# A change to a kernel

A Trainium2 kernel in raw Bass. Each change is traced through the code before it is run; then its result is given, and at the end why.

## The inputs

From the reference program:

~~~python
D_MODEL = 1024
BATCH = 1
SEQ = 1024
DEPTH = 1
GRID_W = 64
CTX_LEN = 256
H_A = 8
KV_A = 2
G_A = H_A // KV_A
DH_A = 64
WINDOW = 128
BLOCK = 128
BAND = BLOCK + 2 * WINDOW
H_B = 8
NOPE_B = 64
ROPE_B = 32
V_B = 64
Q_RANK = 384
KV_RANK = 256
MLA_SCALE = (NOPE_B + ROPE_B) ** -0.5
W_QA = H_A * DH_A
W_KA = KV_A * DH_A
W_VA = KV_A * DH_A
IN_WIDTHS = (W_QA, W_KA, W_VA, Q_RANK, KV_RANK, ROPE_B)
IN_DIM = sum(IN_WIDTHS)
SPLIT_POINTS = tuple(int(v) for v in np.cumsum(IN_WIDTHS)[:-1])
MIX_DIM = H_A * DH_A + H_B * V_B
N_EXPERTS = 16
CAP_FACTOR = 2
D_FF = 512
ROPE_BASE = 10000.0
EPS = 1e-6
CHUNK = 64
GDN_HEADS = 4
GDN_DK = 128
GDN_DV = 128
GDN_CONV = 4
ATT_HEADS = 8
ATT_DH = 64
ATT_BAND = 9
REL_CLIP = 128
D_FF_2 = 2816
FFN_CONV = 3
KEY_A = GDN_HEADS * GDN_DK
VAL_A = GDN_HEADS * GDN_DV
WIDTH_B = ATT_HEADS * ATT_DH
IN_SIZES = (KEY_A, KEY_A, VAL_A, VAL_A, GDN_HEADS, GDN_HEADS,
            WIDTH_B, WIDTH_B, WIDTH_B, D_MODEL, D_MODEL)
D_IN = sum(IN_SIZES)
def setup_inputs(seed=0):
    out = dict(first_inputs(seed))
    for name, value in second_inputs(seed + 1).items():
        if name != "x":
            out[name + "_2"] = value
    return out
def setup_inputs(seed=0):
    import zlib
    import numpy as np
    out = dict(_drawn_inputs(seed))
    spreads = {}
    factors = {'ctx': 2.696,
     'b_mod': 6.66,
     'norm_attn': 8.0,
     'norm_ffn': 6.896,
     'sink': 8.0,
     'q_norm': 8.0,
     'kv_norm': 8.0,
     'w_q_up': 2.856,
     'norm_mix_w_2': 4.714,
     'gdn_norm_w_2': 7.558,
     'norm_ffn_w_2': 13.36,
     'conv_ffn_b_2': 14.256,
     'norm_final_w_2': 7.48,
     'rel_bias_2': 3.419}
    for name, (base, spread) in spreads.items():
        noise = np.random.default_rng([zlib.crc32(name.encode()), seed]).standard_normal(out[name].shape)
        drawn = base * np.exp(spread * noise) if base else spread * noise
        out[name] = __import__('jax').numpy.asarray(drawn.astype(out[name].dtype))
    for name, factor in factors.items():
        out[name] = (out[name] * factor).astype(out[name].dtype)
    return out
~~~

## The kernel

This version passes the check below. Parts that the changes do not touch are left out, as marked.

~~~python
import numpy as np
import concourse.bass as bass
from concourse import mybir
F32 = mybir.dt.float32
BF16 = mybir.dt.bfloat16
U32 = mybir.dt.uint32
I32 = mybir.dt.int32
ALU = mybir.AluOpType
ACT = mybir.ActivationFunctionType
AX = mybir.AxisListType
P = 128
D = 1024
KD = D // P
SEQ, CTX = 1024, 256
NT, NC = SEQ // P, CTX // P
NK = NT + NC
BANK = 512
# ... lines 18 to 20 left out
HB, NOPE, ROPE, VB_ = 8, 64, 32, 64
# ... lines 22 to 24 left out
W_Q, W_K, W_V, W_CKV, W_KR, W_CQ = 0, 512, 640, 768, 1024, 1056
W_IN = 1440
NE, CAP, FF = 16, 128, 512
KF = FF // P
GH, GDK = 4, 128
CHUNK = 64
HS, DS = 8, 64
LEAD = 512
# ... lines 33 to 35 left out
    def __init__(self, eng, sem):
        self.eng, self.sem, self.n = eng, sem, 0
# ... lines 38 to 46 left out
    def __init__(self, nc):
        self.nc = nc
        self.ps = nc.alloc_psum_tensor("banks", [P, 8 * BANK], F32)
        self.base = -(-nc.sbuf_base // 64) * 64
        self.words = (nc.sbuf_usable_end - self.base) // 32 * 8
        self.mine = []
    def sem(self, name):
        self.mine.append(self.nc.alloc_semaphore(name))
        return self.mine[-1]
# ... lines 56 to 61 left out
    def area(self, name, at, *shape, dtype=F32, parts=P):
        n = int(np.prod(shape)) * (2 if dtype == BF16 else 4) // 4
        assert at + n <= self.words, (name, at, n, self.words)
        return self.nc.alloc_sbuf_tensor_at(name, [parts, *shape], dtype, offset=self.base + 4 * at)
    def bank(self, b, n=BANK):
        return self.ps[:, BANK * b:BANK * b + n]
# ... lines 68 to 82 left out
        def _(act):
            for i in range(0, len(groups), 2):
                pieces, target, scale, shift = groups[i]
                act.wait_ge(tp, i + 1)
                src = c.ps[0:target.shape[0], BANK * (i % 8):BANK * (i % 8) + P * len(pieces)]
                nc.scalar.activation(target, src, ACT.Identity, scale=1.0 if scale is None else scale,
                                     bias=0.0 if shift is None else shift).then_inc(by_act, 1)
# ... lines 90 to 104 left out
        last = nc.tensor.matmul(out[32 * (q % 4):32 * (q % 4) + 32, :], silu[:, q, :], w[:, q, :], start=q < 4, stop=q >= 4, skip_group_check=True)
# ... lines 106 to 109 left out
    cleared, silu, sums, copied, columns, link, scales = (c.sem(f"mod_{s}") for s in ("cleared", "silu", "sums", "copied", "columns", "link", "scales"))
    squared, rooted, inverted, normed, turned, by_act, by_dve = (
        c.sem(f"rows_{s}") for s in ("squared", "rooted", "inverted", "normed", "turned", "by_act", "by_dve"))
# ... lines 113 to 191 left out
def project_in(c, k, d, x, junk, slab, part):
# ... lines 193 to 195 left out
    mm, vec, copied, sq, scaled, sd, rs, link, turn = (c.sem(f"in_{s}") for s in
                                                       ("product", "rotated", "copied", "squares", "scaled", "root", "recip", "banks", "link"))
    squared, rooted, inverted, normed, turned, by_act, by_dve = (
        c.sem(f"late_rows_{s}") for s in ("squared", "rooted", "inverted", "normed", "turned", "by_act", "by_dve"))
    SET = 4 * BANK
# ... lines 201 to 318 left out
            def turned_out(slot):
                i = 2 * slot + 1
                dve.wait_ge(turned, i + 1)
                scale, shift = factors(i)
                nc.vector.tensor_scalar(target(i), bank_of(i), scale, shift, ALU.mult, ALU.add).then_inc(by_dve, 1)
# ... lines 324 to 363 left out
            def turned_out(slot):
                i = 2 * slot
                act.wait_ge(turned, i + 1)
                scale, shift = factors(i)
                nc.scalar.activation(target(i), bank_of(i), ACT.Identity, scale=scale, bias=shift).then_inc(by_act, 1)
# ... lines 369 to 401 left out
def project_up(c, k, d, which):
    nc = c.nc
    mm, act_done, vec, kr, link = (c.sem(f"up{which}_{s}") for s in ("product", "copied", "rotated", "shared", "link"))
# ... lines 405 to 458 left out
            def _(pool):
                src = k.kr_key[:, :, :].unsqueeze(2).to_broadcast([P, NK, HB, ROPE])
                for t in range(n):
                    nc.gpsimd.tensor_copy(k.b_tok[:, t, :, NOPE:QKB], src[:, t]).then_inc(kr, 1)
                pool.wait_ge(kr, n)
class Pair:
    def __init__(self, q, keys, values, out, masks=(), sink=None, bias=None):
        self.q, self.keys, self.values, self.out = q, keys, values, out
        self.masks, self.sink, self.bias = masks, sink, bias
        self.tiles = len(values[0])
def attend_pairs(c, k, name, pairs, bufs, bias_in=None, before=None):
    nc = c.nc
    scored, apart, negmax, exped, sunk, inverted, evened, turned, out_act, out_dve, mixed, taken, link = (
        c.sem(f"{name}_{s}") for s in ("scored", "apart", "negmax", "exped", "sunk", "inverted", "evened", "turned", "out_act", "out_dve",
                                       "mixed", "taken", "link"))
    prob, probT, col, pre = bufs
    n = len(pairs)
    TURN, SET = 6, 3
# ... lines 477 to 487 left out
    def scores(u, e, a, m):
        at = SET * BANK * (u % 2) + e * second(u) + a
        return c.ps[:, at:at + m]
    def both(u):
        at = SET * BANK * (u % 2)
# ... lines 493 to 503 left out
    def product(v):
        return c.bank(TURN + use_of_product[v] % 2, P)
    def turn_bank(g, m):
        at = BANK * (TURN + use_of_piece[g] % 2)
        return c.ps[:, at:at + m]
# ... lines 509 to 511 left out
    with nc.Block(no_gpsimd_drain=True) as block:
# ... lines 513 to 515 left out
        def _(pe):
            def turn(s, part):
# ... lines 518 to 526 left out
            for s in range(-2, n + 1):
                u = s + 2
                if u < n:
# ... lines 530 to 533 left out
                    for e, a, key in pair.keys:
# ... lines 535 to 538 left out
                        last = nc.tensor.matmul(scores(u, e, a, m), pair.q[e], key, start=bank not in begun, stop=True,
                                                skip_group_check=True)
# ... lines 541 to 544 left out
                    for e, a, mask in pair.masks:
                        last = nc.tensor.matmul(scores(u, e, a, P), k.ident_bf[:, :], mask, start=False, stop=True,
                                                skip_group_check=True)
# ... lines 548 to 550 left out
                if s >= 1:
# ... lines 552 to 559 left out
                    tiles = pairs[v].tiles
# ... lines 561 to 577 left out
        def _(dve):
            step = Chain(dve, link)
            def inverse(v):
                st = col[:, v % 4]
# ... lines 582 to 586 left out
            for s in range(-2, n + 1):
                u = s + 2
                if u < n:
                    pair, st = pairs[u], col[:, u % 4]
                    dve.wait_ge(scored, u + 1)
                    if u >= 4:
                        dve.wait_ge(evened, 2 * (u - 3))
                    if pre is None:
                        step(nc.vector.reduce_max(st[:, 0, :], both(u), AX.X, negate=True))
                        step(nc.vector.scalar_tensor_tensor(st[:, 1, :], pair.sink, -1.0, st[:, 0, :], ALU.mult, ALU.min))
                        nc.vector.tensor_tensor(st[:, 3, :], pair.sink, st[:, 1, :], ALU.add).then_inc(negmax, 1)
                    else:
                        if u == 0:
                            dve.wait_ge(bias_in, 16)
                        if u >= 2:
                            dve.wait_ge(exped, 2 * (u - 1))
                        m = P * pair.tiles
                        for e in range(2):
                            step.put(nc.vector.tensor_tensor_reduce(out=pre[:, u % 2, e, 0:m], in0=scores(u, e, 0, m), in1=pair.bias[e],
                                                                    scale=1.0, scalar=NEG, op0=ALU.add, op1=ALU.max,
                                                                    accum_out=st[:, 0, e:e + 1]))
                        step.wait()
                        nc.vector.tensor_scalar(st[:, 1, :], st[:, 0, :], -1.0, None, ALU.mult).then_inc(negmax, 1)
# ... lines 610 to 613 left out
                if s >= 1:
                    v = s - 1
                    dve.wait_ge(mixed, v + 1)
                    nc.vector.tensor_copy(pairs[v].out, product(v)).then_inc(taken, 1)
# ... lines 618 to 620 left out
        def _(pool):
            for s, pair in enumerate(pairs):
                m = P * pair.tiles
                pool.wait_ge(inverted, s + 1)
                for e in range(2):
                    nc.gpsimd.tensor_tensor(prob[:, s % 3, e, 0:m], prob[:, s % 3, e, 0:m], col[:, s % 4, 0, e:e + 1].to_broadcast([P, m]),
                                            ALU.mult).then_inc(evened, 1)
        @block.scalar
        def _(act):
            for s in range(-2, n):
                if s >= 0:
                    piece_out(act, s, 0, lambda o, i: nc.scalar.activation(o, i, ACT.Identity), out_act)
                u = s + 2
                if u < n:
                    pair, st = pairs[u], col[:, u % 4]
                    act.wait_ge(negmax, u + 1)
                    if pair.sink is not None:
                        nc.scalar.activation(st[:, 4, :], st[:, 3, :], ACT.Exp).then_inc(sunk, 1)
                    if u >= 3:
                        act.wait_ge(turned, of_pair[u - 3][-1] + 1)
                    m = P * pair.tiles
# ... lines 642 to 770 stand in the diff
    F = k.F
    x_all, later_x = c.area("x_all", F, 4, D), c.area("x_later", F + 36096, 6, D)
    k.hT = c.area("hT", F + 10240, KD, SEQ)
    k.hcT = c.area("hcT", F + 18432, KD, CTX)
    k.w_in = [c.area(f"w_in{i}", F + 20480 + 4096 * i, KD, n) for i, n in enumerate((512, 512, W_IN - 1024))]
    k.junk = k.tmp
    k.w_in_in = [c.sem(f"w_in_in{i}") for i in range(3)]
    k.w_out_in = [c.kept_sem(f"w_out_in{i}") for i in range(2)]
    k.late_in = c.sem("late_constants_in")
    k.tile_in = [c.kept_sem(f"tile_in{t}") for t in range(NK)]
    k.up_in = {"q": c.sem("w_q_up_in"), "kv": c.sem("w_kv_up_in")}
    first_rows(c, k, d, x_all, later_x, c.area("wmod_ring", F + 32000, 3, KD, BANK), c.area("mod_parts", F + 44288, 4, BANK))
    k.qk_tok = c.area("qk_tok", F, NK, 640)
    k.lat_tok = c.area("lat_tok", F + 33024, NK, 640)
    k.kr_key = c.area("kr_key", F + 6400, NK, ROPE)
    k.v_a = c.area("v_a", F + 6720, NK, 128)
    k.raw = c.area("raw", F + 8000, 2, 928)
    k.lstat = c.area("lstat", F + 9856, 3, NK, 2)
# ... lines 789 to 810 left out
    k.OT = c.area("OT", F + 38832, KD, SEQ)
    bufs = (c.area("prob", F + 30464, 3, 2, 5 * P), c.area("probT", F + 34304, 2, 10 * P), c.area("softmax_columns", F + 36864, 4, 5, 2), None)
# ... lines 813 to 816 left out
    for j in range(4):
        for qt in range(NT):
# ... lines 819 to 822 left out
            if m == 3 * P:
                keys = [(0, 2 * BANK // 2, band[0][:, 2 * P:3 * P]), (1, CTX, band[1]), (0, 0, ctx[0]), (1, P, ctx[1][:, P:CTX]),
                        (0, CTX, band[0][:, 0:2 * P]), (1, 0, ctx[1][:, 0:P])]
            else:
                keys = [(0, 0, ctx[0]), (1, 0, ctx[1]), (0, CTX, band[0]), (1, CTX, band[1])]
            masks = []
            for e in range(2):
                if lo < qt:
                    masks.append((e, CTX, k.mask_prev[:, :]))
                if hi > qt:
                    masks.append((e, CTX + P * (hi - lo), k.mask_next[:, :]))
            tiles = [0, 1] + [NC + t for t in range(lo, hi + 1)]
            pairs.append(Pair([k.qT_a[64 * e:64 * e + 64, j, P * qt:P * qt + P] for e in range(2)], keys,
                              [[k.v_a[:, t, 64 * e:64 * e + 64] for t in tiles] for e in range(2)],
                              k.OT[:, j, P * qt:P * qt + P], masks,
                              k.sink[:, :].rearrange("p (e j) -> p j e", e=2)[:, j, :]))
    attend_pairs(c, k, "window", pairs, bufs, before=up_weights)
    k.b_tok = c.area("b_tok", F + 6720, NK, HB, QKB)
    k.qT_b = c.area("qT_b", F + 30464, HB, SEQ, parts=QKB)
    project_up(c, k, d, "q")
    groups = [([k.b_tok[:, t, h, :] for t in g(t0)], k.qT_b[:, h, P * t0:P * t0 + BANK], QKB ** -0.5, None)
              for t0 in (0, 4) for h in range(HB)]
    transpose_groups(c, "turn_qb", groups, k.ident)
    k.v_b = c.area("v_b", F + 14400, NK, 512)
    project_up(c, k, d, "kv")
    k.kT_b = c.area("kT_b", F + 19520, HB, NK * P, parts=QKB)
# ... lines 849 to 862 stand in the diff
        c.sem(f"mix_{s}") for s in ("product", "gated", "summed", "squared", "rooted", "inverted", "normed", "turned", "h_by_act", "h_by_dve",
                                    "logits"))
    shifted, exped, soft, lists, ranked, listed, link = (
        c.sem(f"route_{s}") for s in ("shifted", "exped", "soft", "lists", "ranked", "listed", "link"))
    xn_out, y_out, router_in = [c.sem(f"xn_out{i}") for i in range(4)], c.sem("x1_out"), c.sem("router_in")
    x1, xn, h2T, junk, stat = k.x1, k.xn, k.h2T, k.junk, k.stat
    aff, affT, vals, idxs, idxf, rev, cols, sel = k.route
    wg, wu, wd = k.expert_w
    rated, rows_out = c.sem("route_rated"), c.sem("route_rows_out")
    slab_in, slab_summed, slab_out, gate_made, gate_out = (c.sem(f"gate_f_{s}") for s in ("slab_in", "summed", "copied", "made", "out"))
# ... lines 873 to 875 left out
    with nc.Block(no_gpsimd_drain=True) as block:
        @block.sync
        def _(sp):
            for t in range(NT):
                sp.dma_start(x1[:, t, :], d["x"][0, P * t:P * t + P, :]).then_inc(k.tile_in[t], 16)
            sp.dma_start(k.w_out[1][:, :, :], d["w_out"][1]).then_inc(k.w_out_in[1], 16)
# ... lines 882 to 906 left out
        def _(pe):
            def mix(half, t):
                i = NT * half + t
                if i >= 4:
                    pe.wait_ge(gated, i - 3)
                for q in range(KD):
                    last = nc.tensor.matmul(c.bank(i % 4), k.OT[:, q, P * t:P * t + P], k.w_out[half][:, q, :], start=q == 0, stop=q == KD - 1)
                last.then_inc(product, 1)
            def turn(t):
                pe.wait_ge(normed, t + 1)
                if t:
                    pe.wait_ge(h_by_act, t)
                    pe.wait_ge(h_by_dve, t)
                for q in range(KD):
                    last = nc.tensor.transpose(c.ps[:, 4 * BANK + P * q:4 * BANK + P * q + P], xn[:, t % 4, P * q:P * q + P], k.ident[:, :])
                last.then_inc(turned, 1)
# ... lines 923 to 933 left out
            def pick(t):
                pe.wait_ge(rows_out, t + 1)
                nc.tensor.matmul(c.bank(6 + t // 4)[:, NE * (t % 4):NE * (t % 4) + NE], k.rated[:, t % 2, :], k.pick16[:, :], start=True, stop=True,
                                 skip_group_check=True).then_inc(logits, 1)
# ... lines 938 to 969 left out
        def _(act):
            def turned_out(t):
                act.wait_ge(turned, t + 1)
                if t >= 2:
                    act.wait_ge(rated, t - 1)
                for q in range(4):
                    last = nc.scalar.activation(h2T[:, t % 2, q, :], c.ps[:, 4 * BANK + P * q:4 * BANK + P * q + P], ACT.Identity,
                                                scale=k.scale_f[:, q:q + 1], bias=k.mod[:, 16 + q, 0:1])
                last.then_inc(h_by_act, 1)
            def exponents(b):
                act.wait_ge(shifted, b + 1)
                a = aff[:, :, 32 * b:32 * b + NE]
                nc.scalar.activation(a, a, ACT.Exp).then_inc(exped, 1)
# ... lines 983 to 1005 left out
            for i in range(2):
                act.wait_ge(slab_summed, i + 1)
                nc.scalar.activation(k.gate_part[i][:, :], c.bank(i), ACT.Identity).then_inc(slab_out, 1)
            for i in range(2):
                act.wait_ge(gate_made, i + 1)
                nc.scalar.activation(k.gate_f[:, BANK * i:BANK * i + BANK], c.bank(2 + i), ACT.Identity).then_inc(gate_out, 1)
        @block.vector
        def _(dve):
            step = Chain(dve, link)
            def mixed(half, t):
# ... lines 1016 to 1021 left out
                if i >= 2:
                    dve.wait_ge(summed, i - 1)
                nc.vector.tensor_tensor(tmp, c.bank(i % 4), k.gate_a[:, at], ALU.mult).then_inc(gated, 1)
                dve.wait_ge(gated, i + 1)
                nc.vector.tensor_tensor(x1[:, t, at], tmp, x1[:, t, at], ALU.add).then_inc(summed, 1)
            def turned_out(t):
# ... lines 1028 to 1034 left out
            def normed_tile(t):
                dve.wait_ge(rooted, t + 1)
                nc.vector.reciprocal(stat[:, 2, t:t + 1], stat[:, 1, t:t + 1]).then_inc(inverted, 1)
                dve.wait_ge(inverted, t + 1)
# ... lines 1039 to 1042 left out
            def soften(b, part):
                a, s = aff[:, :, 32 * b:32 * b + NE], cols[:, :, 4 * b:4 * b + 4]
                wide = lambda x: x.unsqueeze(2).to_broadcast([P, 4, NE])
                if part == 0:
                    dve.wait_ge(logits, 4 * b + 4)
                    if b == 0:
                        dve.wait_ge(rows_out, 5)
                    lg = c.bank(6 + b)[:, 0:4 * NE].rearrange("p (t e) -> p t e", e=NE)
                    step(nc.vector.reduce_max(s[:, 0, :], lg, AX.X))
                    nc.vector.tensor_tensor(a, lg, wide(s[:, 0, :]), ALU.subtract).then_inc(shifted, 1)
                else:
                    dve.wait_ge(exped, b + 1)
# ... lines 1055 to 1063 stand in the diff
                if t:
                    turned_out(t - 1)
                if t < NT:
                    normed_tile(t)
                if t == 6:
                    soften(0, 0)
                if t == 7:
                    soften(0, 1)
# ... lines 1072 to 1075 left out
            for r in range(NR):
                top = vals[:, 8 * r:8 * r + 8]
                step(nc.vector.max(top, affT[:, :]))
                step.put(nc.vector.max_index(idxs[:, 8 * r:8 * r + 8], top, affT[:, :]))
                if r < NR - 1:
                    step(nc.vector.match_replace(affT[:, :], top, affT[:, :], -1.0))
# ... lines 1082 to 1104 left out
        def _(sp):
            sp.dma_start(k.norm_rows[:, :], d["norm_final"]).then_inc(k.norm_rows_in, 16)
            for e in range(3, NE):
                sp.wait_ge(s["hidden"], e - 2)
                sp.dma_start(wg[e % 3][:, :, :], d["w_gate"][e]).then_inc(k.wg_in[e % 3], 16)
                sp.dma_start(wu[e % 3][:, :, :], d["w_up"][e]).then_inc(k.wg_in[e % 3], 16)
                sp.wait_ge(s["down"], e - 2)
                sp.dma_start(wd[e % 3][:, :, :], d["w_down"][e]).then_inc(k.wd_in[e % 3], 16)
# ... lines 1113 to 1225 left out
def between_blocks(c, k, d, loads, x, xw, junk, stat, hT, w_z, w_ba, ring, ring_in):
    nc = c.nc
    squared, weighed, weighed_sq, rooted, inverted, scaled, passed, rooted2, inverted2, normed, turned, by_act, by_dve = (
# ... lines 1229 to 1231 left out
    with nc.Block(no_gpsimd_drain=True) as block:
# ... lines 1233 to 1250 left out
        def _(act):
# ... lines 1252 to 1257 left out
            def turned_out(g):
                act.wait_ge(turned, g + 1)
                for q in range(4):
                    last = nc.scalar.activation(hT[:, q, 2 * P * g:2 * P * g + 2 * P], turned_at(g, q), ACT.Identity, scale=k.norm_mix[:, q:q + 1])
                last.then_inc(by_act, 1)
# ... lines 1263 to 1280 left out
        def _(dve):
# ... lines 1282 to 1299 left out
            def turned_out(g):
                dve.wait_ge(turned, g + 1)
                if g == 0:
                    dve.wait_ge(k.second_in, 16 * len(loads))
                for q in range(4, KD):
                    last = nc.vector.tensor_scalar(hT[:, q, 2 * P * g:2 * P * g + 2 * P], turned_at(g, q), k.norm_mix[:, q:q + 1], None, ALU.mult)
                last.then_inc(by_dve, 1)
# ... lines 1307 to 1330 left out
    nc, F = c.nc, k.F
# ... lines 1332 to 1334 left out
    at = F + 23552
# ... lines 1336 to 1367 left out
    def __init__(self, c, k, hT, ring, stage, qkT, d, last_kept):
        self.c, self.k, self.hT, self.ring, self.stage, self.qkT, self.d = c, k, hT, ring, stage, qkT, d
        self.kept = last_kept
        self.product, self.copied = c.sem("side_product"), c.sem("side_copied")
        self.w_in, self.stored = [c.sem(f"side_w_in{i}") for i in range(2)], [c.sem(f"side_stored{i}") for i in range(2)]
        self.loaded = c.sem("side_loaded")
        self.n, self.out, self.points, self.sent, self.fetched = 0, 0, {}, 0, 0
    def plan(self, points):
        at = max(self.points.values(), default=0)
# ... lines 1377 to 1419 left out
    product, copied, weighed, stored = (c.sem(f"z_{s}") for s in ("product", "copied", "weighed", "stored"))
    with nc.Block(no_gpsimd_drain=True) as block:
        @block.sync
        def _(sp):
            sp.dma_start(w_v[:, :, :], d["w_vb"]).then_inc(k.w_v_in, 16)
            for t in range(NT):
                sp.wait_ge(weighed, t + 1)
                sp.dma_start(k.z_dram[t], z[:, t]).then_inc(stored, 16)
            sp.wait_ge(stored, 16 * NT)
# ... lines 1429 to 1472 left out
def delta_features(c, k, d, hT, w, w_in, qv, kT, v_tile, acc, u, sq, T, T3, S, part, rows, w_v):
    nc = c.nc
    rows_out, picked = c.sem("feat_rows_out"), c.sem("feat_picked")
    made, w_summed, first_out, corner_out, combined, tapped, conv, ready, squared, summed = (
        c.sem(f"feat_{s}") for s in ("product", "w_summed", "first_out", "corner_out", "combined", "tapped", "convolved", "ready", "squared",
                                     "summed"))
# ... lines 1479 to 1481 left out
    BANK_OF = {1: 0, 6: 1, 7: 2, 2: 0, 5: 3, 3: 4, 4: 5}
# ... lines 1483 to 1492 left out
        flat, at = qv[:, :, :, :, :].rearrange("p h t r n -> p (h t r n)"), 2 * P * (NT * h + t0) - CHUNK
        last = 2 * P * (NT * h + NT - 1) + CHUNK
# ... lines 1495 to 1499 left out
    def product(f, m):
        return c.bank(BANK_OF[m])
# ... lines 1502 to 1507 left out
        at = (2 * f + g) * K + K - 1 - j
# ... lines 1509 to 1511 left out
        def _(sp):
            for f in range(2, N):
                sp.wait_ge(made, 7 * (f - 1))
                sp.dma_start(w[f % 2][:, :, :], d["w_feat"][f]).then_inc(w_in[f % 2], 16)
# ... lines 1516 to 1639 left out
def delta_tokens(c, k, d, hT, w_v, v, qv, kT, v_tile, kd, kbg, vb, rows, fill):
    nc = c.nc
    rows_link = c.sem("first_rows_link")
    linear, exped, logged, gated, sums, exponents, scaled = (c.sem(f"gates_{s}") for s in ("linear", "exp", "log", "gate", "sums", "exponents",
                                                                                          "scaled"))
    copied, turned, used, stored, link = (c.sem(f"tokens_{s}") for s in ("copied", "turned", "used", "stored", "link"))
    product = k.v_made
    G = k.gates
    T = NT * GH
    by_token = lambda x: x.rearrange("p (t h) -> p t h", h=GH)
    col = lambda r, t: G[:, r, GH * t:GH * t + GH].unsqueeze(2).to_broadcast([P, GH, P])
# ... lines 1651 to 1654 left out
        def _(sp):
            for f in range(2):
                fill.load_weights(sp, f)
            for t in range(NT):
                sp.wait_ge(copied, t + 1)
                sp.dma_start(k.v_dram[t], v[:, t, :]).then_inc(stored, 16)
            sp.wait_ge(stored, 16 * NT)
# ... lines 1662 to 1689 left out
        def _(pool):
            step = Chain(pool, rows_link)
            pool.wait_ge(exponents, 1)
            decay_rows(nc, k, step, *rows, 0)
            decay_rows(nc, k, step, *rows, 1)
# ... lines 1695 to 1753 left out
    col = lambda r: g[:, r, GH * t:GH * t + GH].unsqueeze(2).to_broadcast([P, GH, CHUNK])
# ... lines 1755 to 1759 left out
def delta_inverse(c, k, qv, kT, kbg, vb, PT, w, fill, gates_turned):
    nc = c.nc
    spread, made, exps, exps_q, paired, at, placed, masked, one, base, t1, t1_out, z, sub, fin, uv_out, wt_out, link = (
        c.sem(f"inv_{s}") for s in ("spread", "made", "decay", "decay_q", "paired", "rows", "placed", "masked", "first", "base", "t1", "t1_out",
                                    "z", "sub", "final", "uv_out", "wt_out", "link"))
    gtri, gK, gQ, EK, EQ, LT, Lm, U, X, T = w
    LV, RING, C = 6, 4, CHUNK
    W = GH * C
    def bank(t, b, n=W):
        return c.bank(3 * (t % 2) + b, n)
# ... lines 1770 to 1785 left out
        def _(sp):
            for r in range(2):
                sp.dma_start(k.gates[C * r:C * r + C, G_IN, :], k.gates[C - C * r:2 * C - C * r, G_Q, :]).then_inc(gates_turned, 16)
            for f in range(5):
                fill.load_weights(sp, f + 2)
                fill.store(sp, f)
# ... lines 1792 to 1932 left out
    wq, us, ku, st, sg, ot, link = (c.sem(f"scan_{s}") for s in ("wq", "u", "ku", "state", "decayed", "out", "link"))
# ... lines 1934 to 1937 left out
        def _(sp):
            for t in range(NT):
                for r in range(2):
                    sp.dma_start(z[CHUNK * r:CHUNK * r + CHUNK, t], k.z_dram[t, CHUNK - CHUNK * r:2 * CHUNK - CHUNK * r]).then_inc(k.z_in, 16)
            fill.load_weights(sp, 7)
            fill.store(sp, 5)
# ... lines 1944 to 1964 left out
        def _(act):
            fill.copy_out(act, ("scan", N - 1))
# ... lines 1967 to 1994 left out
def gated_norm(c, k, o, z, tmp, cols, oaT, loads, fill):
    nc = c.nc
    sums, rooted, link, made, turned, out = (c.sem(f"gnorm_{s}") for s in ("sums", "root", "link", "made", "turned", "out"))
    T = NT * GH
# ... lines 1999 to 2001 left out
        def _(sp):
            for i in range(2):
                sp.wait_ge(fill.stored[i], 16 * 3)
            for f in range(6):
                sp.dma_start(fill.qkT[:, f, :], k.qk_dram[f]).then_inc(fill.loaded, 16)
            for dst, src, s in loads:
                sp.dma_start(dst, src).then_inc(s, 16)
# ... lines 2009 to 2046 left out
def mix_branches(c, k, d, hT, aT, bT, big, small, S, T, Ta, Tb, part, pr, sig, w_o, x, slot, xn, norm_row, stat, junk, hT3, ffn_w0):
    nc = c.nc
    G, N = 8, 16
    s_in = [c.sem(f"branch_s_in{i}") for i in range(2)]
    made, rows_summed, w_summed, first_out, corner_out, combined, opened, scaled, mixed = (
        c.sem(f"branch_{s}") for s in ("product", "rows_summed", "w_summed", "first_out", "corner_out", "combined", "opened", "scaled", "mixed"))
    w_o_in, row_in = [c.sem(f"w_out_2_in{i}") for i in range(2)], c.sem("norm_row_in")
    product_o, summed, squared, rooted, inverted, normed, turned, by_act, by_dve, stored = (
        c.sem(f"x3_{s}") for s in ("product", "summed", "squared", "rooted", "inverted", "normed", "turned", "by_act", "by_dve", "stored"))
    H = BANK
    BANK_OF = {1: 0, 6: 1, 7: 2, 2: 0, 5: 3, 3: 4, 4: 5}
# ... lines 2058 to 2081 left out
    def product(g, m):
        return c.bank((6 * g + BANK_OF[m]) % 8)
# ... lines 2084 to 2141 left out
            def turn(t):
                pe.wait_ge(normed, t + 1)
                if t:
                    pe.wait_ge(by_act, t)
                    pe.wait_ge(by_dve, t)
                for q in range(KD):
                    last = nc.tensor.transpose(c.ps[:, 4 * BANK + P * q:4 * BANK + P * q + P], xn[:, t % 4, P * q:P * q + P], k.ident[:, :])
                last.then_inc(turned, 1)
# ... lines 2150 to 2191 left out
            def turned_out(t):
                act.wait_ge(turned, t + 1)
                nc.scalar.activation(hT3[:, 0:4, P * t:P * t + P], c.bank(4).rearrange("p (q n) -> p q n", q=4), ACT.Identity).then_inc(by_act, 1)
# ... lines 2195 to 2251 left out
            def turned_out(t):
                dve.wait_ge(turned, t + 1)
                nc.vector.tensor_copy(hT3[:, 4:8, P * t:P * t + P], c.bank(5).rearrange("p (q n) -> p q n", q=4)).then_inc(by_dve, 1)
# ... lines 2255 to 2298 left out
def ffn_up(c, k, d, hT, w, actT, acc, u, T, S, part, down):
# ... lines 2300 to 2302 left out
        c.sem(f"ffn_{s}") for s in ("product", "rows_summed", "w_summed", "first_out", "corner_out", "combined", "tapped", "convolved",
                                    "silu", "done"))
# ... lines 2305 to 2309 left out
    BANK_OF = {1: 0, 6: 1, 7: 2, 2: 0, 5: 3, 3: 4, 4: 5}
# ... lines 2311 to 2315 left out
    def product(f, m):
        return c.bank((6 * f + BANK_OF[m]) % 8)
# ... lines 2318 to 2447 left out
    used, a_summed, b_summed, made, added, squared, meaned, rooted, inverted, scaled, stored = (
        c.sem(f"down_{s}") for s in ("used", "a_summed", "b_summed", "product", "added", "squared", "mean", "root", "inverse", "scaled",
                                     "stored"))
# ... lines 2451 to 2462 left out
        left, _, right, _, _ = PRODUCTS[s // N]
# ... lines 2464 to 2493 left out
        def _(pool):
            for i, s in enumerate(with_sum):
                (one, two), op, _, _, _ = PRODUCTS[s // N]
                if i >= 4:
                    wait_used(pool, with_sum[i - 4])
                nc.gpsimd.tensor_tensor(sums[:, i % 4, :], one(s % N), two(s % N), op).then_inc(a_summed, 1)
# ... lines 2500 to 2596 left out
    at = [k.F2]
# ... lines 2598 to 2628 left out
    top = c.words - NT * D
# ... lines 2630 to 2652 left out
    B, W = M + 8192, M + 28672
# ... lines 2654 to 2662 left out
    bias = c.area("band_bias", M + 16384, HS, 5 * P)
# ... lines 2664 to 2668 left out
        def _(pe):
            pe.wait_ge(fill.loaded, 16 * 6)
            pe.wait_ge(h_in[0], 16 * NT)
    c.recycle()
    obT = c.area("obT", c.words - 8192, 4, SEQ)
    bufs = (c.area("band_prob", M + 8192, 3, 2, 5 * P), c.area("band_probT", M + 21504, 2, 10 * P), c.area("band_cols", M + 24064, 4, 5, 2),
            c.area("band_pre", M + 24448, 2, 2, 5 * P))
    pairs = []
    for i in range(HS // 2):
        for qt in range(NT):
# ... lines 2679 to 2706 left out
    acc, u = c.area("ffn_acc", M, 2, SEQ), c.area("ffn_u", M + 2048, 2, SEQ)
# ... lines 2708 to 2868 left out
~~~

## The check

Each version is built for the chip and then run in the instruction-level simulator with its race detector on. The run must end, and the outputs must be finite and agree with the reference within bounds. A version can fail by a data race, a semaphore race, a deadlock, NaN or inf, wrong values, a read of memory that it has not written, or a refusal by the build. The simulator fills memory that was never written with NaN and refuses most reads of bytes that still belong to an earlier tile.

## Change 1, to the kernel above

~~~diff
--- before.py
+++ after.py
@@ -642,129 +642,178 @@
                     for e in range(2):
                         nc.scalar.activation(prob[:, u % 3, e, 0:m], scores(u, e, 0, m) if pre is None else pre[:, u % 2, e, 0:m],
                                              ACT.Exp, bias=st[:, 1, e:e + 1], accum_out=st[:, 2, e:e + 1]).then_inc(exped, 1)
-def attend_latent(c, k, name, heads, bufs, before=None):
+class Query:
+    def __init__(self, q, keys, values, out):
+        self.q, self.keys, self.values, self.out = q, keys, values, out
+def attend_by_keys(c, k, name, units, bufs, before=None):
     nc = c.nc
-    scored, negmax, exped, evened, turned, out_act, out_dve, mixed, taken, link = (
-        c.sem(f"{name}_{s}") for s in ("scored", "negmax", "exped", "evened", "turned", "out_act", "out_dve", "mixed", "taken", "link"))
-    prob, probT, col = bufs
-    n, W, HALF = 2 * len(heads), NK * P, NK // 2
-    TURN = 5
-    def scores(u):
-        return c.ps[:, W * (u % 2):W * (u % 2) + W]
-    def cuts(u):
-        at = W * (u % 2)
-        edges = [at] + [b for b in range(0, 8 * BANK, BANK) if at < b < at + W] + [at + W]
-        cuts = [(a - at, b - at) for a, b in zip(edges, edges[1:])]
-        return (cuts[:2], cuts[2:]) if u % 2 == 0 else (cuts[1:], cuts[:1])
-    def product(p):
-        return c.bank(7, P)
-    PART = ((0, 4), (4, 4), (8, 2))
-    def turn_bank(u, i):
-        at = BANK * (TURN + (3 * u + i) % 2)
-        return c.ps[:, at:at + P * PART[i][1]]
-    def turned_out(eng, u, i):
-        if i == 1:
-            eng.wait_ge(out_dve, u + 1)
-        else:
-            eng.wait_ge(out_act, 2 * u + (1 if i == 0 else 2))
-    def place(u, i):
-        a, m = PART[i]
-        return probT[:, (u // 2) % 2, u % 2, P * a:P * (a + m)]
+    scored, evicted, maxed, turned, negmax, spread, shifted, exped, summed, mixed, totalled, inverted, spread_back, taken = (
+        c.sem(f"{name}_{s}") for s in ("scored", "evicted", "maxed", "turned", "negmax", "spread", "shifted", "exped", "summed", "mixed",
+                                       "totalled", "inverted", "spread_back", "taken"))
+    ready, taken_one = c.sem(f"{name}_ones_set"), c.sem(f"{name}_inverse_out")
+    prob, acc, top, col = bufs
+    n, QB, LAG = len(units), 2 * P, 14
+    END = NK * n + LAG + 5
+    half = lambda x: x.rearrange("p (e m) -> p e m", e=2)
+    def score_bank(g):
+        return c.bank(g % 4)
+    def tile(u, j):
+        return prob[:, u % 2, j, :]
+    def tiles(u, i):
+        return prob[:, u % 2, 2 * i:2 * i + 2, :]
+    def product(u):
+        return c.bank(6 + u % 2)
     with nc.Block(no_gpsimd_drain=True) as block:
-        if before is not None:
-            block.sync(before)
+        @block.sync
+        def _(sp):
+            before(sp, scored)
         @block.tensor
         def _(pe):
-            def turn(u, i):
-                g = 3 * u + i
-                if g >= 2:
-                    turned_out(pe, (g - 2) // 3, (g - 2) % 3)
-                a, m = PART[i]
-                for j in range(m):
-                    last = nc.tensor.transpose(turn_bank(u, i)[:, P * j:P * j + P], prob[:, u % 3, P * (a + j):P * (a + j) + P],
-                                               k.ident[:, :])
+            def score(u, j):
+                g = NK * u + j
+                if g >= 4:
+                    pe.wait_ge(evicted, g - 3)
+                for e in range(2):
+                    last = nc.tensor.matmul(score_bank(g)[:, QB * e:QB * e + QB], units[u].keys[e][:, P * j:P * j + P], units[u].q[e],
+                                            start=True, stop=True, skip_group_check=True)
+                last.then_inc(scored, 1)
+            def turn(u):
+                pe.wait_ge(maxed, 5 * u + 5)
+                if u:
+                    pe.wait_ge(negmax, u)
+                for i in range(4):
+                    last = nc.tensor.transpose(c.bank(4)[:, P * i:P * i + P], top[:, u % 2, 0, P * i:P * i + P], k.ident[:, :])
                 last.then_inc(turned, 1)
-            def mix(p, half):
-                out = product(p)
-                if half == 0:
-                    for u in (2 * p, 2 * p + 1):
-                        turned_out(pe, u, 1)
-                        turned_out(pe, u, 2)
-                    if p:
-                        pe.wait_ge(taken, p)
-                for j in range(HALF * half, HALF * half + HALF):
+            def spread_max(u):
+                pe.wait_ge(negmax, u + 1)
+                if u:
+                    pe.wait_ge(shifted, 5 * u)
+                for i in range(4):
+                    last = nc.tensor.transpose(c.bank(5)[:, P * i:P * i + P], col[:, u % 2, 0, i:i + 1].to_broadcast([P, P]), k.ident[:, :])
+                last.then_inc(spread, 1)
+            def mix(u, j):
+                pe.wait_ge(exped, 5 * u + j // 2 + 1)
+                if j == 0 and u >= 2:
+                    pe.wait_ge(taken, u - 1)
+                for e in range(2):
+                    last = nc.tensor.matmul(product(u)[64 * e:64 * e + 64, 0:QB], units[u].values[e][j], tile(u, j)[:, QB * e:QB * e + QB],
+                                            start=j == 0, stop=j == NK - 1, skip_group_check=True)
+                last.then_inc(mixed, 1)
+            def total(u):
+                pe.wait_ge(summed, 5 * u + 5)
+                if u == 0:
+                    pe.wait_ge(ready, 1)
+                for i in range(4):
+                    last = nc.tensor.matmul(product(u)[:, QB + i:QB + i + 1], acc[:, u % 2, 0, P * i:P * i + P], k.one[:, :],
+                                            start=True, stop=True, skip_group_check=True)
+                last.then_inc(totalled, 1)
+            def spread_inverse(u):
+                pe.wait_ge(inverted, u + 1)
+                for j in range(2):
                     for e in range(2):
-                        last = nc.tensor.matmul(out[64 * e:64 * e + 64, :], heads[p].values[e][j],
-                                                probT[:, p % 2, e, P * j:P * j + P], start=j == 0, stop=j == NK - 1,
-                                                skip_group_check=True)
-                if half == 1:
-                    last.then_inc(mixed, 1)
-            def score(u, part):
-                for a, b in cuts(u)[part]:
-                    last = nc.tensor.matmul(scores(u)[:, a:b], heads[u // 2].q[u % 2], heads[u // 2].keys[u % 2][:, a:b],
-                                            start=True, stop=True, skip_group_check=True)
-                return last
-            for s in range(-2, n + 2):
-                u = s + 2
+                        last = nc.tensor.matmul(product(u)[64 * e:64 * e + 64, QB + P * j:QB + P * j + P],
+                                                col[:, u % 2, 1, 2 * e + j:2 * e + j + 1].to_broadcast([P, 64]), k.ident[:, :],
+                                                start=True, stop=True, skip_group_check=True)
+                last.then_inc(spread_back, 1)
+            for g in range(END):
+                u, j = divmod(g, NK)
                 if u < n:
-                    if u >= 2:
-                        pe.wait_ge(exped, u - 1)
-                    score(u, 0)
-                if 0 <= s < n:
-                    pe.wait_ge(evened, s + 1)
-                    turn(s, 0)
-                if u < n:
-                    if u:
-                        pe.wait_ge(exped, u)
-                    score(u, 1).then_inc(scored, 1)
-                if 0 <= s < n:
-                    turn(s, 1)
-                if s >= 2:
-                    mix(s // 2 - 1, s % 2)
-                if 0 <= s < n:
-                    turn(s, 2)
+                    score(u, j)
+                if j == 0 and 1 <= u <= n:
+                    turn(u - 1)
+                if j == 1 and 1 <= u <= n:
+                    spread_max(u - 1)
+                if 0 <= g - LAG < NK * n:
+                    mix(*divmod(g - LAG, NK))
+                v, i = divmod(g - LAG - NK, NK)
+                if i == 1 and 0 <= v < n:
+                    total(v)
+                if i == 3 and 0 <= v < n:
+                    spread_inverse(v)
         @block.vector
         def _(dve):
-            step = Chain(dve, link)
-            for s in range(-2, n + 2):
-                u = s + 2
-                if 0 <= u - 1 < n:
-                    st = col[:, (u - 1) // 2 % 4, :, (u - 1) % 2:(u - 1) % 2 + 1]
-                    dve.wait_ge(exped, u)
-                    step(nc.vector.reciprocal(st[:, 2, :], st[:, 1, :]))
-                    nc.vector.tensor_scalar(prob[:, (u - 1) % 3, :], prob[:, (u - 1) % 3, :], st[:, 2, :], None, ALU.mult).then_inc(evened, 1)
-                if u < n:
-                    st = col[:, (u // 2) % 4]
-                    dve.wait_ge(scored, u + 1)
-                    nc.vector.reduce_max(st[:, 0, u % 2:u % 2 + 1], scores(u), AX.X, negate=True).then_inc(negmax, 1)
-                if 0 <= s < n:
-                    dve.wait_ge(turned, 3 * s + 2)
-                    if s >= 4:
-                        dve.wait_ge(mixed, s // 2 - 1)
-                    nc.vector.tensor_copy(place(s, 1), turn_bank(s, 1)).then_inc(out_dve, 1)
-                if s >= 3 and s % 2 == 1:
-                    p = s // 2 - 1
-                    dve.wait_ge(mixed, p + 1)
-                    nc.vector.tensor_copy(heads[p].out, product(p)).then_inc(taken, 1)
+            nc.vector.memset(k.one[:, :], 1.0).then_inc(ready, 1)
+            def highest(u, i):
+                dve.wait_ge(evicted, NK * u + 2 * i + 2)
+                if i == 1:
+                    if u >= 2:
+                        dve.wait_ge(turned, u - 1)
+                    nc.vector.tensor_tensor(top[:, u % 2], tiles(u, 0), tiles(u, 1), ALU.max).then_inc(maxed, 1)
+                else:
+                    dve.wait_ge(maxed, 5 * u + i - 1)
+                    nc.vector.tensor_tensor(top[:, u % 2], top[:, u % 2], tiles(u, i), ALU.max).then_inc(maxed, 1)
+                if i == 4:
+                    dve.wait_ge(maxed, 5 * u + 4)
+                    nc.vector.tensor_tensor(top[:, u % 2, 0, :], top[:, u % 2, 0, :], top[:, u % 2, 1, :], ALU.max).then_inc(maxed, 1)
+            def highest_of(u):
+                dve.wait_ge(turned, u + 1)
+                if u >= 2:
+                    dve.wait_ge(spread, u - 1)
+                nc.vector.reduce_max(col[:, u % 2, 0, :], c.bank(4).rearrange("p (i m) -> p i m", i=4), AX.X, negate=True).then_inc(negmax, 1)
+            def shift(u, i):
+                if i == 0:
+                    dve.wait_ge(spread, u + 1)
+                if i < 2:
+                    dve.wait_ge(maxed, 5 * u + 1)
+                nc.vector.tensor_tensor(tiles(u, i), tiles(u, i), c.bank(5).unsqueeze(1).to_broadcast([P, 2, 2 * QB]), ALU.add).then_inc(shifted, 1)
+            def invert(u):
+                dve.wait_ge(totalled, u + 1)
+                if u >= 2:
+                    dve.wait_ge(spread_back, u - 1)
+                nc.vector.reciprocal(col[:, u % 2, 1, :], product(u)[:, QB:QB + 4]).then_inc(inverted, 1)
+            def take(u):
+                dve.wait_ge(spread_back, u + 1)
+                dve.wait_ge(mixed, NK * u + NK)
+                nc.vector.tensor_copy(k.inverse[:, :], product(u)[:, QB:2 * QB]).then_inc(taken_one, 1)
+                dve.wait_ge(taken_one, u + 1)
+                nc.vector.tensor_tensor(units[u].out, product(u)[:, 0:QB], k.inverse[:, :], ALU.mult).then_inc(taken, 1)
+            for g in range(END):
+                u, j = divmod(g, NK)
+                if j == 0 and 1 <= u <= n:
+                    highest_of(u - 1)
+                if 1 <= u <= n and j % 2:
+                    shift(u - 1, j // 2)
+                if u < n and j % 2 and j > 1:
+                    highest(u, j // 2)
+                v, i = divmod(g - LAG - NK, NK)
+                if i == 2 and 0 <= v < n:
+                    invert(v)
+                if i == 4 and 0 <= v < n:
+                    take(v)
+        @block.gpsimd
+        def _(pool):
+            for u in range(n):
+                for i in range(1, 5):
+                    pool.wait_ge(exped, 5 * u + i + 1)
+                    if i == 1:
+                        if u >= 2:
+                            pool.wait_ge(totalled, u - 1)
+                        nc.gpsimd.tensor_tensor(acc[:, u % 2], tiles(u, 0), tiles(u, 1), ALU.add).then_inc(summed, 1)
+                    else:
+                        pool.wait_ge(summed, 5 * u + i - 1)
+                        nc.gpsimd.tensor_tensor(acc[:, u % 2], acc[:, u % 2], tiles(u, i), ALU.add).then_inc(summed, 1)
+                pool.wait_ge(summed, 5 * u + 4)
+                nc.gpsimd.tensor_tensor(acc[:, u % 2, 0, :], acc[:, u % 2, 0, :], acc[:, u % 2, 1, :], ALU.add).then_inc(summed, 1)
         @block.scalar
         def _(act):
-            for s in range(-2, n):
-                if s >= 0:
-                    act.wait_ge(turned, 3 * s + 1)
-                    if s >= 4:
-                        act.wait_ge(mixed, s // 2 - 1)
-                    nc.scalar.activation(place(s, 0), turn_bank(s, 0), ACT.Identity).then_inc(out_act, 1)
-                u = s + 2
+            def evict(u, j):
+                g = NK * u + j
+                act.wait_ge(scored, g + 1)
+                if u >= 2:
+                    act.wait_ge(mixed, NK * (u - 2) + j + 1)
+                    act.wait_ge(summed, 5 * (u - 2) + max(j // 2, 1))
+                nc.scalar.activation(tile(u, j), score_bank(g), ACT.Identity).then_inc(evicted, 1)
+            def exponents(u, i):
+                act.wait_ge(shifted, 5 * u + i + 1)
+                nc.scalar.activation(tiles(u, i), tiles(u, i), ACT.Exp).then_inc(exped, 1)
+            for g in range(END):
+                u, j = divmod(g, NK)
                 if u < n:
-                    st = col[:, (u // 2) % 4]
-                    act.wait_ge(negmax, u + 1)
-                    if u >= 3:
-                        act.wait_ge(turned, 3 * (u - 3) + 3)
-                    nc.scalar.activation(prob[:, u % 3, :], scores(u), ACT.Exp, bias=st[:, 0, u % 2:u % 2 + 1],
-                                         accum_out=st[:, 1, u % 2:u % 2 + 1]).then_inc(exped, 1)
-                if s >= 0:
-                    act.wait_ge(turned, 3 * s + 3)
-                    nc.scalar.activation(place(s, 2), turn_bank(s, 2), ACT.Identity).then_inc(out_act, 1)
+                    evict(u, j)
+                if j % 2 == 0:
+                    v, i = (u - 1, j // 2 - 1) if j else (u - 2, 4)
+                    if 0 <= v < n:
+                        exponents(v, i)
 def first_attention(c, k, d, upto=99):
     nc = c.nc
     g = lambda t: list(range(t, t + 4))
@@ -849,14 +898,17 @@
     groups = [([k.b_tok[:, t, h, :] for t in ts], k.kT_b[:, h, P * ts[0]:P * ts[0] + P * len(ts)], None, None)
               for ts in ([0, 1, 2, 3], [4, 5, 6, 7], [8, 9]) for h in range(HB)]
     transpose_groups(c, "turn_kb", groups, k.ident)
-    bufs = (c.area("prob_b", F + 5440, 3, NK * P), c.area("probT_b", F + 9280, 2, 2, NK * P), c.area("softmax_columns_b", F, 4, 3, 2))
-    heads = [Pair([k.qT_b[:, 2 * i + e, P * qt:P * qt + P] for e in range(2)], [k.kT_b[:, 2 * i + e, :] for e in range(2)],
-                  [[k.v_b[:, t, 64 * (2 * i + e):64 * (2 * i + e) + 64] for t in range(NK)] for e in range(2)],
-                  k.OT[:, 4 + i, P * qt:P * qt + P]) for i in range(HB // 2) for qt in range(NT)]
-    k.w_out = [c.area("w_out0", F + 1024, KD, BANK), c.area("w_out1", F + 5120, KD, BANK)]
-    def out_weights(sp):
+    k.one, k.inverse = c.area("one", F, 1), c.area("inverse", F + 64, 2 * P)
+    bufs = (c.area("prob_b", F + 320, 2, NK, 4 * P), c.area("prob_sums", F + 10560, 2, 2, 4 * P), c.area("highest", F + 12608, 2, 2, 4 * P),
+            c.area("softmax_columns_b", F + 8, 2, 2, 4))
+    units = [Query([k.qT_b[:, 2 * i + e, 2 * P * qb:2 * P * qb + 2 * P] for e in range(2)], [k.kT_b[:, 2 * i + e, :] for e in range(2)],
+                   [[k.v_b[:, t, 64 * (2 * i + e):64 * (2 * i + e) + 64] for t in range(NK)] for e in range(2)],
+                   k.OT[:, 4 + i, 2 * P * qb:2 * P * qb + 2 * P]) for i in range(HB // 2) for qb in range(NT // 2)]
+    k.w_out = [c.area("w_out0", F + 19520, KD, BANK), c.area("w_out1", F + 5120, KD, BANK)]
+    def out_weights(sp, scored):
+        sp.wait_ge(scored, NK * len(units) // 2)
         sp.dma_start(k.w_out[0][:, :, :], d["w_out"][0]).then_inc(k.w_out_in[0], 16)
-    attend_latent(c, k, "latent", heads, bufs, before=out_weights)
+    attend_by_keys(c, k, "latent", units, bufs, before=out_weights)
 def mix_and_route(c, k, d):
     nc = c.nc
     product, gated, summed, squared, rooted, inverted, normed, turned, h_by_act, h_by_dve, logits = (
@@ -1055,9 +1107,9 @@
                     step(nc.vector.reduce_sum(s[:, 1, :], a, AX.X))
                     step(nc.vector.reciprocal(s[:, 1, :], s[:, 1, :]))
                     nc.vector.tensor_tensor(a, a, wide(s[:, 1, :]), ALU.mult).then_inc(soft, 1)
-            step(nc.vector.memset(aff[:, :, :], 0.0))
             for t in range(NT):
                 mixed(0, t)
+            step(nc.vector.memset(aff[:, :, :], 0.0))
             for t in range(NT + 1):
                 if t < NT:
                     mixed(1, t)
~~~

### Trace

1. Hunks in order.
 - `attend_latent` becomes `attend_by_keys`: banks 0-3 hold scores, bank 4 the turned maxima, bank 5 the spread maxima, banks 6-7 the products. SBUF is `prob`, `acc`, `top`, `col`, and there are new semaphores.
 - `first_attention`: new areas `one`, `inverse`, `prob_b`, `prob_sums`, `highest` and `softmax_columns_b`; 16 units instead of 32 heads; `w_out0` moves to F+19520 and its load waits on `scored`.
 - `mix_and_route`: the memset of `aff` moves after the first eight `mixed` calls.

2. Score ring. `score` waits `evicted >= g - 3` before using bank g%4; g=4 waits for 1, so bank 0 has been emptied. The last trip, g=159, waits for 156. `evict` waits `scored >= g + 1`. Each unit part is a [128,256] output, and two fill one bank of 512 fp32. Start flags on both halves are harmless, since neither half accumulates. The ring closes.

3. Maximum path. For u=0, `highest(0,1)` at g=3 waits evicted 4; i=2, 3, 4 follow at g=5, 7, 9, and the folded one makes maxed 5. `turn(0)` at PE g=10 waits maxed 5, DVE `highest_of(0)` waits turned 1, and `spread_max(0)` waits negmax 1. `shift(0,0)` waits spread 1. Is bank 5 overwritten while DVE still reads it? `spread_max(1)` waits `shifted >= 5`, all five shifts of unit 0. Bank 4 is protected by `negmax >= u`. Closed.

4. Slot reuse of `prob`. `evict(2,0)` waits mixed 1 and summed 1, so mix(0,0) and the first Pool sum have finished with that tile. `evict(2,9)` waits mixed 10 and summed 4; the sum of tiles 8 and 9 is Pool's fourth increment. Closed.

5. Does the lag deadlock? `evict(2,0)` stands at ACT g=20, and mix(0,0) stands at PE g=14, needing exped 1 from ACT g=12. `evict(2,8)` needs mixed 9, which needs exped 5, and `exponents(0,4)` is issued at ACT g=20. `total(0)` at PE g=25 needs summed 5, which Pool makes after exped 5. No cycle appears.

6. Product banks. Mix writes columns 0-255 of bank 6+u%2; mix(u,9) falls at g=10u+23 and `total` at 10u+25, so the start in `total` clears bits only after accumulation ended. Mix(u+2,0) waits `taken >= u + 1`. DVE reads columns 256-259 after `totalled`, and `spread_inverse` waits `inverted`. In `take`, `inverse` is overwritten by the next unit only after that unit's `spread_back`, which follows its `inverted`, issued on DVE after `taken`'s instruction, with one PSUM tensor input per instruction. Closed.

7. `w_out0` at F+19520 covers 8 * 512 = 4096 words, F+19520 to F+23616, inside `kT_b` (8 * 1280 words from F+19520): heads 0, 1, 2 and part of 3. The load waits `scored >= 10*16//2 = 80`. Units run i outer and qb inner with four qb each, so 80 scores finish units 0-7, heads 0-3. The Trainium skill's tensor page says matmuls complete in program order, so the load is safe.

8. Areas in words from F. `one` 0-1, `softmax_columns_b` 8 to 24, `inverse` 64 to 320. `prob_b` is 2*10*512 = 10240, from 320 to 10560. `prob_sums` is 2*2*512 = 2048, from 10560 to 12608. `highest` is 2*2*512 = 2048, from 12608 to 14656. Does it end below the live values? `k.v_b = c.area("v_b", F + 14400, NK, 512)` covers 14400 to 19520. So `highest` runs 256 words past the start of `v_b`. Both are F32 by default, and `area` asserts only the upper end of the memory, so this check lets it through.

9. Which bytes coincide? `top[:, 1, 1, :]` sits at 14144 to 14656; its elements 256-511 lie on `v_b[:, 0, 0:256]`, token tile 0 of heads 0-3. Those are still needed: units 0-7 read `k.v_b[:, t, 64 * (2 * i + e):...]` with t=0 in `mix(u, 0)`, and unit 0 reads words 14400 to 14528.

10. Is the write ordered with the read? DVE writes `top[:, u % 2]` for u=1 in `highest(1,1)` at g=13, after `evicted >= 14` (u < 2, so no `turned` wait). PE reads `v_b` in `mix(0,0)` at g=14, after `exped >= 1`. That increment follows `shift(0,0)`, which DVE issues at g=11, before the write, so it does not carry the write. In the other direction, `evict(1,3)` skips its mixed wait because u < 2, so `evicted >= 14` does not follow mix(0,0); it rests only on score(1,3), ahead of mix(0,0) on PE. Nothing orders the two accesses in either direction. The same holds for `highest(1,2)` at g=15, and for unit 2 against `highest(3,1)`, whose evictions wait only for mixes of unit 1.

11. Odd units: `mix(1,0)` waits exped 6, which follows shift(1,0), issued after the writes of u=1. On a chip it therefore reads maxima in place of values, an ordered but wrong result.

12. Remaining hunk. The memset of `aff` still precedes the softmax by `step`, on the same DVE stream; what `aff` overlays stands in left-out lines.

13. Weighing: the `highest` / `v_b` overlap gives an unordered DVE write against a PE read at the second unit, and this holds on every schedule because no semaphore joins them. The words of step 11 would be read only later, in `mix(1,0)`. The forecast is a data race in SBUF; the overlap of step 11 would remain behind it.

Verdict before the run: it fails with a data race (chance of passing: 3 in 100).

### Result

The version failed with a data race.

~~~text
RaceCondition: Single-core race (core 0)
WRITE(highest_4201) without proper synchronization with prior op READ(v_b_3896) which is PE instruction #1671, but this WRITE is only synchronized with PE instructions through #1668.
Prior Instruction I-4264 :  PE Matmult wait:S[latent_exped]>=1 out=[dt.float32@banks_set+3072:[[4096, 64], [1, 256]]] in=[dt.float32@prob_b_4199_set:[[10240, 128], [1, 256]], dt.float32@v_b_3896_set:[[5120, 128], [1, 64]]] start_tensor_calc=True stop_tensor_calc=False tile_size=(128, 64) tile_position=(0, 0) 
Current Instruction I-5557 : DVE TensorTensor wait:S[latent_evicted]>=14 out=[dt.float32@highest_4201_set+1024:[[2048, 128], [1, 1024]]] in=[dt.float32@prob_b_4199_set+5120:[[10240, 128], [1, 1024]], dt.float32@prob_b_4199_set+6144:[[10240, 128], [1, 1024]]] op=AluOpType.max  update:S[latent_maxed]++1
~~~

## Trying a fix

Steps 8 to 10 found this fault. `highest_4201_set+1024` is `top[:, 1]`, written by DVE `highest(1,1)` after only `latent_evicted>=14`. The earlier operation is the PE read of `v_b_3896` in `mix(0,0)`, instruction #1671; the write is synchronized only through #1668.

~~~diff
--- before.py
+++ after.py
@@ -765,7 +765,7 @@
                 dve.wait_ge(spread_back, u + 1)
                 dve.wait_ge(mixed, NK * u + NK)
-                nc.vector.tensor_copy(k.inverse[:, :], product(u)[:, QB:2 * QB]).then_inc(taken_one, 1)
+                nc.vector.tensor_copy(units[u].out, product(u)[:, QB:2 * QB]).then_inc(taken_one, 1)
                 dve.wait_ge(taken_one, u + 1)
-                nc.vector.tensor_tensor(units[u].out, product(u)[:, 0:QB], k.inverse[:, :], ALU.mult).then_inc(taken, 1)
+                nc.vector.tensor_tensor(units[u].out, product(u)[:, 0:QB], units[u].out, ALU.mult).then_inc(taken, 1)
             for g in range(END):
                 u, j = divmod(g, NK)
@@ -899,6 +899,6 @@
               for ts in ([0, 1, 2, 3], [4, 5, 6, 7], [8, 9]) for h in range(HB)]
     transpose_groups(c, "turn_kb", groups, k.ident)
-    k.one, k.inverse = c.area("one", F, 1), c.area("inverse", F + 64, 2 * P)
-    bufs = (c.area("prob_b", F + 320, 2, NK, 4 * P), c.area("prob_sums", F + 10560, 2, 2, 4 * P), c.area("highest", F + 12608, 2, 2, 4 * P),
+    k.one = c.area("one", F, 1)
+    bufs = (c.area("prob_b", F + 64, 2, NK, 4 * P), c.area("prob_sums", F + 10304, 2, 2, 4 * P), c.area("highest", F + 12352, 2, 2, 4 * P),
             c.area("softmax_columns_b", F + 8, 2, 2, 4))
     units = [Query([k.qT_b[:, 2 * i + e, 2 * P * qb:2 * P * qb + 2 * P] for e in range(2)], [k.kT_b[:, 2 * i + e, :] for e in range(2)],
~~~

Dropping `inverse` frees its 256 words. `prob_b` then covers F+64 to F+10304, `prob_sums` runs to F+12352, and `highest` ends exactly at F+14400, where `v_b` starts. The inverse passes through the unit's own fp32 slice of `OT`, and the multiply waits `taken_one` before rereading it in place. The other semaphore counts stay as traced. The remaining risk is a fault that the early stop hid, most likely around `w_out0` and the left-out placements of `mix_and_route`. Chance of passing: 84 in 100.

The patched version passed the check.

The pass confirms that the patched version is clean in the simulator; it was not run on a chip. The patch cures the fault: `highest` now ends at F+14400, and no wait was added. It gives up only the separate `inverse` area and leaves no word spare before `v_b`. The left-out lines raised no further fault. The moved `aff` memset and the new place of `w_out0` passed with the rest but were not tested alone.

## Why change 1 failed

The rule, that a write needs an order after an earlier read of overlapping bytes, comes from the message. Before the change the layout protected these lines: `probT_b` held 5120 words from F+9280 and so ended exactly where `v_b` starts, and the assert in `area` played no part. A chip would be harmed too (not run): the write destroys values that later units read.

The trace in hindsight. Steps 8 to 10 decided it. One claim in step 10 is false: "The same holds for `highest(1,2)` at g=15". That max waits evicted 16, which needs `score(1, 5)`, issued on PE after `mix(0, 0)`, and the Trainium skill's TensorE page says matmuls complete in program order, so it is ordered. `highest(3, 1)` against `mix(2, 0)` is unordered as stated. The wrong values of step 11 cannot arise in the patched version, where no words of `highest` and `v_b` are shared. Step 12 rested partly on left-out lines; the patched version keeps that hunk unchanged and passed the check.

To carry over. When a change lays out new areas by hand beside live ones, check each area's end in words against the start of every neighbour still read later, since the assert in `area` checks only the end of the memory.
